# A change to a kernel

A Trainium2 kernel in raw Bass. Each change is traced through the code before it is run; then its result is given, and at the end why.

## The inputs

From the reference program:

~~~python
D_MODEL = 1024
BATCH = 1
SEQ = 256
DEPTH = 2
N_MIXERS = 3
D_PLE = 256
NORM_EPS = 1e-6
Q_BLOCK = 128
NEG_INF = -1e30
MLA_HEADS = 16
MLA_Q_RANK = 384
MLA_KV_RANK = 256
MLA_NOPE = 64
MLA_ROPE = 32
MLA_V = 64
ROPE_THETA = 10000.0
DIL_PATTERNS = ((128, 1), (512, 4), (2048, 16))
DIL_GROUPS = len(DIL_PATTERNS)
DIL_HEADS = 16
DIL_HEAD_DIM = 64
REL_BUCKETS = 32
REL_MAX_DIST = 2048
FOX_HEADS = 16
FOX_HEAD_DIM = 64
D_FF = -(-8 * D_MODEL // (3 * 256)) * 256
HEAD_DIM = 64
N_MIX_HEADS = D_MODEL // HEAD_DIM
CONV_WIDTH = D_MODEL // 4
CONV_GROUPS = CONV_WIDTH // HEAD_DIM
RET_HEADS = (N_MIX_HEADS - CONV_GROUPS) // 2
MOBA_HEADS = N_MIX_HEADS - CONV_GROUPS - RET_HEADS
RET_WIDTH = RET_HEADS * HEAD_DIM
MOBA_WIDTH = MOBA_HEADS * HEAD_DIM
IN_COLS = 4 * RET_WIDTH + 3 * MOBA_WIDTH + 3 * CONV_WIDTH
CONV_K = 3
RET_CHUNK = 128
MOBA_BLOCK = 256
MOBA_TOPK = 3
MOBA_Q_CHUNK = 16
REL_MAX_DIST_2 = 128
ROPE_BASE = 10000.0
DN_ALPHA = (2.0 * DEPTH) ** 0.25
def setup_inputs(seed=0):
    out = dict(first_inputs(seed))
    for name, value in second_inputs(seed + 1).items():
        if name != "x":
            out[name + "_2"] = value
    return out
def setup_inputs(seed=0):
    import zlib
    import numpy as np
    out = dict(_drawn_inputs(seed))
    spreads = {}
    factors = {'rel_bias_2': 4.709}
    for name, (base, spread) in spreads.items():
        noise = np.random.default_rng([zlib.crc32(name.encode()), seed]).standard_normal(out[name].shape)
        drawn = base * np.exp(spread * noise) if base else spread * noise
        out[name] = jnp.asarray(drawn.astype(out[name].dtype))
    for name, factor in factors.items():
        out[name] = (out[name] * factor).astype(out[name].dtype)
    return out
~~~

## The kernel

This version passes the check below. Parts that the changes do not touch are left out, as marked.

~~~python
from contextlib import ExitStack, contextmanager
import math
import numpy as np
import concourse.bass as bass
from concourse import mybir
F32 = mybir.dt.float32
F32R = mybir.dt.float32r
I32 = mybir.dt.int32
BF16 = mybir.dt.bfloat16
ALU = mybir.AluOpType
ACT = mybir.ActivationFunctionType
AX = mybir.AxisListType
P = 128
SEQ = 256
TB = SEQ // P
D = 1024
KT = D // P
D_FF = 2816
# ... lines 19 to 27 stand in the diff
MLA_A = MLA_Q + MLA_KV + ROPE
MLA_HD = NOPE + ROPE
MLA_GROUP = 4
MLA_STEPS = 16 // MLA_GROUP
DIL = ((128, 1), (512, 4), (2048, 16))
NG = len(DIL)
PAIRS = 8
HD = 64
RH = 6
RW = RH * HD
BUCKETS = 32
CAUSAL_W = P + 2 * P
SPAN = 3 * P
NEG = -1e30
RMS_EPS, LN_EPS = 1e-6, 1e-5
ALPHA = 4.0 ** 0.25
MLA_WIDTHS = (3 * MLA_GROUP * MLA_HD, 2 * MLA_GROUP * NOPE, 2 * MLA_GROUP * MLA_V)
DIL_WIDTHS = (W, W, W, 3 * 384, 3 * 384, 2 * 384)
PROJ_N, FFN_OUT_N = KT // 2, FT // 2
TAIL1 = PROJ_N + FT + FFN_OUT_N + PROJ_N + 1
TAIL2 = PROJ_N + FT + FFN_OUT_N
MIX2_WIDTHS = (W,) * 9 + (3 * 384, 3 * 384, 2 * 384) + (W,) * 3
STAGES = (
    ("w_mla_a", 1, (W, W, W)),
    ("w_mla_heads", MLA_STEPS, MLA_WIDTHS),
    ("w_tail0", TAIL1 // GROUP, (W,) * GROUP),
    ("w_dil", PAIRS, DIL_WIDTHS),
    ("w_tail1", TAIL1 // GROUP, (W,) * GROUP),
    ("w_mix2", 1, MIX2_WIDTHS),
    ("w_tail2", TAIL2 // GROUP, (W,) * GROUP), ("w_tail2b", 1, (W,) * (TAIL2 % GROUP)),
    ("w_mix3", 1, MIX2_WIDTHS),
    ("w_tail3", TAIL2 // GROUP, (W,) * GROUP), ("w_tail3b", 1, (W,) * (TAIL2 % GROUP)),
)
CHUNKS = sum(n * len(ws) for _, n, ws in STAGES)
C_MLA_A = 0
C_MLA = 3
C_TAIL0 = C_MLA + MLA_STEPS * 3
C_DIL = C_TAIL0 + TAIL1
C_TAIL1 = C_DIL + PAIRS * 6
C_L2 = C_TAIL1 + TAIL1
C_L3 = C_L2 + len(MIX2_WIDTHS) + TAIL2
FIRST = (C_TAIL0, C_TAIL1, C_L2 + len(MIX2_WIDTHS), C_L3 + len(MIX2_WIDTHS))
C_WO = FIRST
C_IN = tuple(c + PROJ_N for c in FIRST)
C_OUT = tuple(c + FT for c in C_IN)
C_GATE = tuple(c + FFN_OUT_N for c in C_OUT[:2])
C_PROJ = tuple(c + PROJ_N for c in C_GATE)
C_MIX = (C_MLA_A, C_DIL, C_L2, C_L3)
TURN_TILES = (8, 5, 8, 8, 8, 8, 8, 8, 3, 8, 8, 3, 8)
(T_MLA, T_MLA_C, T_FFN0, T_PLE0, T_DIL, T_FFN1, T_PLE1,
 T_MIX2, T_RET2, T_FFN2, T_MIX3, T_RET3, T_FFN3) = range(len(TURN_TILES))
T_FFN = (T_FFN0, T_FFN1, T_FFN2, T_FFN3)
TURN_HALVES = tuple((n + 3) // 4 for n in TURN_TILES)
TURN_BANKS = tuple(TB * n for n in TURN_HALVES)
BANKS_BEFORE = tuple(sum(TURN_BANKS[:t]) for t in range(len(TURN_TILES)))
TURN_AT = {T_MLA_C: (0, 1, 2, 7), T_PLE0: (2, 3, 4, 5), T_FFN0: (7, 0, 1, 2), T_DIL: (0, 1, 2, 3), T_FFN1: (5, 6, 7, 2), T_MIX2: (0, 1, 2, 3),
           T_FFN2: (4, 5, 2, 3), T_FFN3: (4, 5, 2, 3),
           T_RET2: (6, 7), T_RET3: (6, 7)}
Y_AT = {("wo", 0): (3, 5), ("wo", 1): (0, 3), ("out", 0): (0, 6)}
# ... lines 87 to 93 stand in the diff
R_AT = {T_FFN0: 7, T_DIL: 7, T_FFN1: 0}
BIAS_AT = (0, 1, 2, 7)
GAINED = (T_MLA, T_MLA_C, T_FFN0, T_DIL, T_FFN1)
YS = (("wo", 0), ("out", 0), ("proj", 0), ("wo", 1), ("out", 1), ("proj", 1), ("wo", 2), ("out", 2), ("wo", 3), ("out", 3))
def turn_at(t):
    return TURN_AT.get(t, (4, 5, 6, 7))
def turn_parts(t, tb):
    for k in range(TURN_HALVES[t]):
        b = tb * TURN_HALVES[t] + k
        yield b, turn_at(t)[b], range(4 * k, min(4 * k + 4, TURN_TILES[t]))
def y_at(name, l):
    return Y_AT.get((name, l), (0, 2))
def y_chunk(name, l):
    return {"wo": lambda: C_WO[l] + PROJ_N, "out": lambda: C_OUT[l] + FFN_OUT_N, "proj": lambda: C_PROJ[l] + 1}[name]() - 1
def rows_of(t):
    return TB * (t - T_FFN0)
def build(nc, x, pT, positions, inv_freq, gain_fm, gain_rows, onehot, rel_table, rel_table_2, causal, decay,
          ret_cos, ret_sin, ffn_conv, mix_conv, identity, weights, out):
    heads_all = NG * 16 + RH
    bias_rows = nc.dram_tensor("bias_rows", [heads_all, SPAN], F32, kind="Internal").ap()
    bias_tiles = nc.dram_tensor("bias_tiles", [heads_all, P, 2 * P], F32, kind="Internal").ap()
    ctx = ExitStack()
    with ctx:
        def sb(name, shape, dt=F32, at=ctx):
            return at.enter_context(nc.sbuf_tensor(name, shape, dt))
        def sem(name):
            return ctx.enter_context(nc.semaphore(name))
        with ExitStack() as part:
            raw = sb("raw", [P, SLOTS, W], F32, part)
        w_lo = sb("w_lo", [P, SLOTS, W], F32R)
        w_hi = sb("w_hi", [P, SLOTS, W], F32R)
        h = sb("h", [P, TB, D])
        t1 = sb("t1", [P, TB, D])
        xt_hi = sb("xt_hi", [P, KT, SEQ], F32R)
        xt_lo = sb("xt_lo", [P, KT, SEQ], F32R)
        ot_hi = sb("ot_hi", [P, KT, SEQ], F32R)
        ot_lo = sb("ot_lo", [P, KT, SEQ], F32R)
        p_raw = sb("p_raw", [P, 2, 2, SEQ])
        gbuf = sb("gbuf", [P, 2, D])
        ident = sb("ident", [P, P])
        mask = sb("mask", [P, CAUSAL_W])
        gains = sb("gains", [P, len(GAINED), KT])
        fconv = sb("fconv", [P, 2, FT, 3])
        mconv = sb("mconv", [P, 2, 2, 3])
        rcos = sb("rcos", [P, TB, HD // 2])
# ... lines 139 to 159 left out
        with ExitStack() as part:
            ht_hi = sb("ht_hi", [P, FT, SEQ], F32R, part)
            ht_lo = sb("ht_lo", [P, FT, SEQ], F32R, part)
# ... lines 163 to 202 left out
        psum = ctx.enter_context(nc.psum_tensor("psum", [P, 8, BANK], F32))
# ... lines 204 to 213 left out
        landed = [sem(f"landed{s}") for s in range(SLOTS)]
        hi_split = sem("hi_split")
        lo_split = sem("lo_split")
        chunk_used = sem("chunk_used")
# ... lines 218 to 234 left out
        rows_copied = sem("rows_copied")
# ... lines 236 to 238 left out
        r_turned = sem("r_turned")
# ... lines 240 to 312 left out
        def _(sp):
            def load_x(tb):
                sp.dma_start(h[:, tb, :], x[tb * P:(tb + 1) * P, :]).then_inc(x_in[tb], 16)
            def stream(name, i, u, c):
                width = STAGE_WIDTHS[name][u]
                off = sum(STAGE_WIDTHS[name][:u])
                if c >= SLOTS:
                    sp.wait_ge(chunk_used, c - SLOTS + 1)
                src = weights[name][i, :, off:off + width]
                sp.dma_start(raw[:, c % SLOTS, 0:width], src).then_inc(landed[c % SLOTS], 16)
# ... lines 323 to 349 left out
        def _(pool):
            for c, width in enumerate(WIDTHS):
                s = c % SLOTS
                pool.wait_ge(hi_split, c + 1)
                nc.gpsimd.tensor_tensor(w_lo[:, s, 0:width], raw[:, s, 0:width], w_hi[:, s, 0:width].bitcast(F32),
                                        ALU.subtract).then_inc(lo_split, 1)
        @block.tensor
        def _(pe):
            def mm(dst, lhsT, rhs, start, stop):
                return nc.tensor.matmul(dst, lhsT, rhs, start=start, stop=stop)
            def split_x(dst, x_hi, x_lo, hi, lo, start, stop):
                mm(dst, x_hi, hi, start, False)
                mm(dst, x_hi, lo, False, False)
                return mm(dst, x_lo, hi, False, stop)
            def split_w(dst, hi, lo, x_hi, x_lo, start, stop):
                mm(dst, hi, x_hi, start, False)
                mm(dst, hi, x_lo, False, False)
                return mm(dst, lo, x_hi, False, stop)
            def chunk(c, cols):
                pe.wait_ge(lo_split, c + 1)
                s = c % SLOTS
                n = W // cols
                return (w_hi[:, s, 0:n * cols].rearrange("p (k n) -> p k n", n=cols),
                        w_lo[:, s, 0:n * cols].rearrange("p (k n) -> p k n", n=cols))
            def arrive(t, tb, kt):
                if t is not None and kt % 4 == 0:
                    pe.wait_ge(xt_ready, BANKS_BEFORE[t] + tb * TURN_HALVES[t] + kt // 4 + 1)
            def rows_product(c, cols, kts, lhs, banks, first, last, t=None):
                hi, lo = chunk(c, cols)
                for tb in range(TB):
                    tok = slice(tb * P, (tb + 1) * P)
                    for j, kt in enumerate(kts):
                        arrive(t, tb, kt)
                        ins = split_x(banks[tb], lhs[0][:, kt, tok], lhs[1][:, kt, tok], hi[:, j, :], lo[:, j, :],
                                      first and j == 0, last and j == len(kts) - 1)
                ins.then_inc(chunk_used, 1)
            def begin(t, cs, cols, part):
                last = len(cs) - 1
                views = []
                for k, c in enumerate(cs):
                    if k == last:
                        turn_block(t, 1)
                    views.append(chunk(c, cols))
# ... lines 393 to 399 stand in the diff
                    firsts, bank = ROWS_AT[t][0], ROWS_AT[t][tb][k]
                    if tb == 1 and bank in firsts:
                        pe.wait_ge(rows_copied, TB * BEGUN_BEFORE[t] + firsts.index(bank) + 1)
                    for kt in range(KT):
                        arrive(t, tb, kt)
                        ins = split_x(psum[:, bank, 0:2 * P], xt_hi[:, kt, tok], xt_lo[:, kt, tok],
                                      hi[:, kt, :], lo[:, kt, :], kt == 0, kt == KT - 1)
                    ins.then_inc(chunk_used if tb == 1 else rows_made, 1)
                views = []
                for k in range(held):
                    if k == held - 1:
# ... lines 411 to 419 stand in the diff
                            at = half * SEQ + tb * P
# ... lines 421 to 427 stand in the diff
                    f = slice(half * P, (half + 1) * P)
                    for kt in range(KT):
                        ins = split_w(psum[:, bank, half * SEQ:(half + 1) * SEQ], hi[:, kt, f], lo[:, kt, f],
                                      xt_hi[:, kt, :], xt_lo[:, kt, :], kt == 0, kt == KT - 1)
                ins.then_inc(chunk_used, 1)
            def wide_chunk(c, m, n, lhs, at, down=False):
                hi, lo = chunk(c + m, D)
                for tb in range(TB):
                    ins = wide_block(tb, m, hi, lo, n, lhs, at, down)
                ins.then_inc(chunk_used, 1)
            def wide_block(tb, m, hi, lo, n, lhs, at, down=False, midway=None):
                tok = slice(tb * P, (tb + 1) * P)
                dst = [psum[:, at[tb] + nb, :] for nb in range(2)]
                col = [slice(nb * BANK, (nb + 1) * BANK) for nb in range(2)]
                for j in range(2):
                    if midway is not None and j == 1:
                        midway()
                    start, stop = m + j == 0, m == n - 1 and j == 1
                    kt = 2 * (n - 1 - m if down else m) + j
                    a_hi, a_lo = lhs[0][:, kt, tok], lhs[1][:, kt, tok]
                    for nb in range(2):
                        mm(dst[nb], a_hi, hi[:, j, col[nb]], start, False)
                    for nb in range(2):
                        mm(dst[nb], a_hi, lo[:, j, col[nb]], False, False)
                    for nb in range(2):
                        ins = mm(dst[nb], a_lo, hi[:, j, col[nb]], False, stop)
                return ins
            def wide_end(c, n, lhs, at, then, late, down=False, ready=lambda k: None):
                first = n - HOLD
                views = []
                for k in range(HOLD):
                    views.append(chunk(c + first + k, D))
                    ready(k)
                    ins = wide_block(0, first + k, *views[k], n, lhs, at, down)
                ins.then_inc(y0_ready, 1)
                for k, view in enumerate(views):
                    if k == HOLD - 1 and then is not None:
                        turn_early = lambda: turn_block(then, 0)
                        if not late:
                            turn_early()
                        ins = wide_block(1, first + k, *view, n, lhs, at, down, turn_early if late else None)
                    else:
                        ins = wide_block(1, first + k, *view, n, lhs, at, down)
                    ins.then_inc(chunk_used, 1)
            def turn_block(t, tb, src=h):
                pe.wait_ge(rows_ready, rows_of(t) + tb + 1)
                turn_tiles(t, tb, src)
            def turn_tiles(t, tb, src):
                for b, bank, kts in turn_parts(t, tb):
                    for n, kt in enumerate(kts):
                        ins = nc.tensor.transpose(psum[:, bank, n * P:(n + 1) * P], src[:, tb, kt * P:(kt + 1) * P], ident[:, :])
                    ins.then_inc(turned, 1)
            def turn_r(count, t):
                pe.wait_ge(r_ready, count)
                for tb in range(TB):
                    ins = mm(psum[:, R_AT[t], tb * P:(tb + 1) * P], rstd[:, tb:tb + 1].to_broadcast([P, P]), ident[:, :], True, True)
                ins.then_inc(r_turned, 1)
# ... lines 485 to 497 stand in the diff
                pe.wait_ge(hidden_ready, l * FT + FT)
                wide_end(C_OUT[l], FFN_OUT_N, (ht_hi, ht_lo), y_at("out", l), (T_PLE0, T_PLE1, T_MIX3, None)[l], l >= 2)
            ot = (ot_hi, ot_lo)
            def wo(l, m):
                wide_chunk(C_WO[l], m, PROJ_N, ot, y_at("wo", l), l >= 2)
            def wo_part(l, m):
                hi, lo = chunk(C_WO[l] + m, D)
                return lambda tb, midway=None: wide_block(tb, m, hi, lo, PROJ_N, ot, y_at("wo", l), False, midway)
            def ple(l, t, then):
                gate_at, proj_at = (0, 2), (4, 6)
                def gate_part(m, hi, lo, tb):
                    arrive(t, tb, 0)
                    arrive(t, tb, 4)
                    return wide_block(tb, m, hi, lo, PROJ_N, xt, gate_at)
                begin(t, range(C_GATE[l], C_GATE[l] + 3), D, gate_part)
                gate3 = chunk(C_GATE[l] + 3, D)
                wide_block(0, 3, *gate3, PROJ_N, xt, gate_at).then_inc(gate0_ready, 1)
                pe.wait_ge(p_ready, l + 1)
                proj = chunk(C_PROJ[l], D)
                wide_block(0, 0, *proj, 1, ot, proj_at).then_inc(y0_ready, 1)
                wide_block(1, 3, *gate3, PROJ_N, xt, gate_at).then_inc(chunk_used, 1)
                turn_block(then, 0)
                wide_block(1, 0, *proj, 1, ot, proj_at).then_inc(chunk_used, 1)
            pe.wait_ge(ident_in, 16)
            for tb in range(TB):
                pe.wait_ge(x_in[tb], 16)
                turn_tiles(T_MLA, tb, h)
            for half in range(2):
                rows_product(half, BANK, range(4 * half, 4 * half + 4), xt,
                             [psum[:, 0, :], psum[:, 2, :]], half == 0, half == 1, T_MLA)
            rows_product(2, MLA_A - BANK, range(KT), xt,
                         [psum[:, 1, 0:MLA_A - BANK], psum[:, 3, 0:MLA_A - BANK]], True, True)
            pe.wait_ge(a_copied, TB)
            for tb in range(TB):
                turn_tiles(T_MLA_C, tb, a_rows)
            gq, gk = MLA_GROUP * MLA_HD, MLA_GROUP * NOPE
            def mla_gemm(at, t=None):
                c = C_MLA + 3 * at
                rows_product(c, gq, range(3), xt, [psum[:, 3, 0:gq], psum[:, 4, 0:gq]], True, True, t)
                if t is not None:
# ... lines 538 to 623 left out
            wo3(1, lambda: turn_block(T_FFN0, 0)).then_inc(chunk_used, 1)
            ffn(0)
            ple(0, T_PLE0, T_DIL)
            def d_tiles(u, pair):
# ... lines 628 to 631 left out
                tiles_product(C_DIL + 6 * pair + u, u % 2)
            def d_values(n, pair):
# ... lines 634 to 636 left out
                rows_product(C_DIL + 6 * pair + 3 + n, 3 * P, kts, xt, [psum[:, 3, 0:3 * P], psum[:, 4, 0:3 * P]],
# ... lines 638 to 644 left out
                for g in range(NG):
                    q, k = dqk[rows, par, g, 0, :], dqk[rows, par, g, 1, :]
                    mm(psum[:, 5, g * P:(g + 1) * P], q[:, 0:P], k[:, 0:P], True, True)
                    ins = mm(flat[:, 6 * BANK + g * SEQ:6 * BANK + (g + 1) * SEQ], q[:, P:SEQ], k[:, :], True, True)
                ins.then_inc(d_scored, 1)
            def d_turn(pair, hh):
                pe.wait_ge(d_exped, 4 * pair + 2 * hh + 2)
                for j in range(3 * NG):
                    ins = nc.tensor.transpose(flat[:, 5 * BANK + j * P:5 * BANK + (j + 1) * P],
                                              prob1[:, j * P:(j + 1) * P], ident[:, :])
                ins.then_inc(d_turned, 1)
            def d_values_sum(pair, par):
                pe.wait_ge(d_pt, 2 * pair + 2)
                pe.wait_ge(d_copied, pair + 1)
                if pair > 0:
                    pe.wait_ge(d_ready, pair)
                pe.wait_ge(d_inverted, 2 * pair + 2)
                for qb in range(2):
                    spread(2, SEQ + qb * P, qb, 0)
                for g in range(NG):
                    for hh in range(2):
                        rows = slice(64 * hh, 64 * hh + 64)
                        mm(psum[rows, 2, 0:P], dv[:, par, 0, g, hh, :], probT1[:, hh, g, :], g == 0, g == NG - 1)
                for g in range(NG):
                    for kb in range(2):
                        for hh in range(2):
                            rows = slice(64 * hh, 64 * hh + 64)
                            ins = mm(psum[rows, 2, P:SEQ], dv[:, par, kb, g, hh, :], probT1[:, hh, NG + 2 * g + kb, :],
                                     g == 0 and kb == 0, g == NG - 1 and kb == 1)
                ins.then_inc(d_summed, 1)
            def d_step(pair):
                par, nxt = pair % 2, pair + 1
                d_scores(pair, par, 0)
                d_tiles(0, nxt)
                d_turn(pair, 0)
                d_tiles(1, nxt)
                d_scores(pair, par, 1)
                d_tiles(2, nxt)
                d_turn(pair, 1)
                d_values(0, nxt)
# ... lines 685 to 692 stand in the diff
            for pair in range(PAIRS - 1):
                d_step(pair)
            last = PAIRS - 1
            d_scores(last, 1, 0)
            pe.wait_ge(d_ready, 2)
            pe.wait_ge(d_copied, PAIRS)
            wo(1, 0)
            d_turn(last, 0)
            pe.wait_ge(d_ready, 4)
            wo1 = wo_part(1, 1)
            wo1(0)
            d_scores(last, 1, 1)
            pe.wait_ge(d_ready, 6)
            wo2 = wo_part(1, 2)
            wo2(0)
            d_turn(last, 1)
            wo1(1).then_inc(chunk_used, 1)
            d_values_sum(last, 1)
            pe.wait_ge(d_ready, PAIRS)
            wo3 = wo_part(1, 3)
            wo3(0).then_inc(y0_ready, 1)
            wo2(1).then_inc(chunk_used, 1)
            wo3(1, lambda: turn_block(T_FFN1, 0)).then_inc(chunk_used, 1)
            ffn(1)
            ple(1, T_PLE1, T_MIX2)
            for l in (2, 3):
                n = l - 2
                c = C_MIX[l]
                t = (T_MIX2, T_MIX3)[n]
                def mix_bank(b, tb):
                    return psum[:, b % 2 + 2 * tb, :]
                def mix_part(k, hi, lo, tb):
                    b, half = divmod(k, 2)
                    arrive(t, tb, 4 * half)
                    tok = slice(tb * P, (tb + 1) * P)
                    for j in range(4):
                        kt = 4 * half + j
                        ins = split_x(mix_bank(b, tb), xt_hi[:, kt, tok], xt_lo[:, kt, tok], hi[:, j, :], lo[:, j, :],
                                      kt == 0, kt == KT - 1)
                    return ins
# ... lines 733 to 811 left out
        @block.scalar
        def _(act):
            def hi_part(c):
                s = c % SLOTS
                act.wait_ge(landed[s], 16 * (c // SLOTS + 1))
                width = WIDTHS[c]
                nc.scalar.activation(w_hi[:, s, 0:width], raw[:, s, 0:width], ACT.Copy).then_inc(hi_split, 1)
            begun = [0]
            def ahead(c, lead=2):
                while begun[0] < min(c + lead + 1, CHUNKS):
                    hi_part(begun[0])
                    begun[0] += 1
            def turn_hi_block(t, dst, tb):
                tok = slice(tb * P, (tb + 1) * P)
                for b, at, kts in turn_parts(t, tb):
                    act.wait_ge(turned, BANKS_BEFORE[t] + b + 1)
                    for n, kt in enumerate(kts):
                        src = psum[:, at, n * P:(n + 1) * P]
                        if t in GAINED:
                            ins = nc.scalar.activation(dst[:, kt, tok], src, ACT.Copy, scale=table_of(gains, GAINED, t, kt))
                    if t not in GAINED:
                        ins = nc.scalar.activation(dst[:, kts.start:kts.stop, tok],
                                                   psum[:, at, 0:len(kts) * P].rearrange("p (k t) -> p k t", t=P), ACT.Copy)
                    ins.then_inc(turned_hi, 1)
            def squares(tb, src, col, n=D, at=0):
                return nc.scalar.activation(unused[tb][:, at:at + src.shape[-1]], src, ACT.Square, scale=n ** -0.5,
                                            accum_out=stat[:, col:col + 1])
            def h_squares(tb):
                squares(tb, h[:, tb, :], 2 * TB + tb).then_inc(h_squared, 1)
            def y_squares(y, tb):
                if tb == 0:
                    act.wait_ge(y0_ready, YS.index(y) + 1)
                else:
                    act.wait_ge(chunk_used, y_chunk(*y) + 1)
                rows = y_rows(y, tb)
                for half in range(2):
                    squares(tb, rows[:, half * BANK:(half + 1) * BANK], 2 * tb + half, at=half * BANK).then_inc(squared, 1)
            def border(t, y, c, normed):
                held = BEGUN.get(t, 0)
                for tb in range(TB):
                    if y is not None:
# ... lines 853 to 860 stand in the diff
                        act.wait_ge(rows_ready, rows_of(t) + tb + 1)
                        h_squares(tb)
                ahead(c + 1, LEAD)
                copy_rows(t, 0, range(max(held - 2, 0), held))
                ahead(c + 2, LEAD)
                copy_rows(t, 1, range(held))
            def copy_rows(t, tb, ks):
                for k in ks:
                    if tb == 0:
                        act.wait_ge(rows_made, BEGUN_BEFORE[t] + k + 1)
                    else:
                        act.wait_ge(chunk_used, FIRST_OF[t] + k + 1)
                    nc.scalar.activation(first_rows[:, k, tb, :], psum[:, ROWS_AT[t][tb][k], 0:2 * P],
                                         ACT.Copy).then_inc(rows_copied, 1)
            def load_gain(row, slot):
                act.dma_start(gbuf[:, slot, :], gain_rows[row:row + 1, :].to_broadcast([P, D])).then_inc(g_in[slot], 16)
            def ffn(l):
                func = ACT.Silu if l < 2 else ACT.Gelu
                ahead(C_IN[l], LEAD)
                for u in range(FT):
                    act.wait_ge(conv_ready, l * FT + u + 1)
                    nc.scalar.activation(gate[:, u % LANES, :], conv[:, u % LANES, :], func).then_inc(gate_ready, 1)
                    ahead(C_IN[l] + u + 1, LEAD)
                if l < 2:
                    nc.scalar.activation(ot_hi[:, 0:2, :], p_raw[:, l], ACT.Copy).then_inc(p_hi_ready, 1)
                else:
                    load_norm(2 * (l - 2) + 1)
                for m in range(1, FFN_OUT_N - 1):
                    ahead(C_OUT[l] + m, LEAD)
                last = C_OUT[l] + FFN_OUT_N - 1
                if l < 2:
                    border((T_PLE0, T_PLE1)[l], ("out", l), last, False)
                elif l == 2:
                    border(T_MIX3, None, last, False)
            def load_norm(count):
                act.wait_ge(rows_ready, rows_of((T_FFN2, T_MIX3, T_FFN3)[count - 1]) + TB)
                for slot in range(2):
                    load_gain(4 + 2 * count + slot, slot)
            def ple(l, then):
                for m in range(PROJ_N):
                    ahead(C_GATE[l] + m, LEAD)
# ... lines 902 to 908 left out
                border(then, None, C_PROJ[l], then == T_DIL)
            ahead(-2)
# ... lines 911 to 913 left out
            ahead(-1)
# ... lines 915 to 917 left out
            ahead(0)
            load_gain(0, 0)
            load_gain(1, 1)
            for c in range(1, 3):
                ahead(c)
# ... lines 923 to 940 left out
            def mla_heads(at, between=None, after=None):
                c = C_MLA + 3 * at
                ahead(c)
# ... lines 944 to 964 left out
                ahead(c + 1)
# ... lines 966 to 995 left out
            ahead(C_MLA + 2)
# ... lines 997 to 1003 left out
            ahead(C_MLA + 5)
# ... lines 1005 to 1008 left out
            for step in range(1, MLA_STEPS - 1):
# ... lines 1010 to 1012 left out
                ahead(C_MLA + 3 * step + 5)
                mla_out(step)
            last = MLA_STEPS - 1
            ahead(C_WO[0])
            mla_exp(last)
            ahead(C_WO[0] + 1)
            mla_pT(last)
            ahead(C_WO[0] + 1, LEAD)
            mla_out(last)
            ahead(C_WO[0] + 2, LEAD)
            border(T_FFN0, ("wo", 0), C_WO[0] + 3, True)
            load_gain(2, 0)
            ffn(0)
            ple(0, T_DIL)
# ... lines 1027 to 1035 left out
            def d_chunk(u, pair):
                ahead(C_DIL + 6 * pair + u)
            def d_copy(pair):
                par = pair % 2
                act.wait_ge(chunk_used, C_DIL + 6 * pair + 6)
# ... lines 1041 to 1059 left out
                d_chunk(0, nxt)
                d_exp(pair, 0)
                d_chunk(1, nxt)
                d_pcopy(pair, 0)
                d_chunk(2, nxt)
                d_exp(pair, 1)
                d_chunk(3, nxt)
                d_pcopy(pair, 1)
                d_chunk(4, nxt)
                d_out(pair)
                d_chunk(5, nxt)
                d_copy(nxt)
            act.wait_ge(tiles_stored, 16)
            load_dbias(0, 0)
            for u in range(6):
                d_chunk(u, 0)
            act.wait_ge(r_ready, 3)
            d_copy(0)
            for pair in range(PAIRS - 1):
                d_step(pair)
            last = PAIRS - 1
            d_exp(last, 0)
            ahead(C_WO[1])
            d_pcopy(last, 0)
            ahead(C_WO[1] + 1)
            d_exp(last, 1)
            d_pcopy(last, 1)
            ahead(C_WO[1] + 1, LEAD)
            d_out(last)
            ahead(C_WO[1] + 2, LEAD)
            border(T_FFN1, ("wo", 1), C_WO[1] + 3, True)
            load_gain(4, 0)
            ffn(1)
            ple(1, T_MIX2)
            load_gain(5, 1)
            for l in (2, 3):
                n = l - 2
                c = C_MIX[l]
                act.wait_ge(rows_ready, rows_of((T_MIX2, T_MIX3)[n]) + TB)
                m_src = bias_tiles[NG * 16:, :, :].rearrange("h q k -> q h k")
                act.dma_start(mbias[:, :, near], m_src[:, :, P:2 * P]).then_inc(mbias_in, 16)
# ... lines 1101 to 1108 stand in the diff
                        src = psum[:, b % 2 + 2 * tb, :]
                        if b < 2:
                            ins = nc.scalar.activation(ret[:, tb, b * BANK:(b + 1) * BANK], src, ACT.Copy)
                        else:
                            nc.scalar.activation(ret[:, tb, 2 * BANK:3 * RW], src[:, 0:split], ACT.Copy)
# ... lines 1114 to 1140 stand in the diff
                nc.scalar.activation(probT2[:, 16:18, :].rearrange("p j q -> p (j q)"), psum[:, 1, 0:SEQ],
                                     ACT.Copy).then_inc(m_pt, 1)
                nc.scalar.activation(probT2[:, 0:16, :].rearrange("p j q -> p (j q)"), flat[:, 4 * BANK:],
                                     ACT.Copy).then_inc(m_pt, 1)
                act.wait_ge(ret_centered, n + 1)
                nc.scalar.activation(t1[:, :, RW:2 * RW], psum[:, 2:4, 0:RW], ACT.Square).then_inc(ret_squared, 1)
                ahead(c + 14, LEAD)
                if n == 1:
                    load_norm(2)
                act.wait_ge(m_summed, n + 1)
                nc.scalar.activation(ot_hi[:, 3:6, :].rearrange("p j t -> p (j t)"), flat[:, 4 * BANK:4 * BANK + 3 * SEQ],
                                     ACT.Copy).then_inc(m_hi, 1)
                ahead(C_WO[l], LEAD)
                for tb in range(TB):
                    turn_hi_block((T_RET2, T_RET3)[n], ot_hi, tb)
                for m in range(1, PROJ_N - 1):
                    ahead(C_WO[l] + m, LEAD)
                border(T_FFN[l], None, C_WO[l] + PROJ_N - 1, False)
                ffn(l)
        @block.vector
        def _(dve):
            v = nc.vector
            steps = [0, None, 0]
            def step(ins):
                steps[0] += 1
                ins.then_inc(dve_step, 1)
                dve.wait_ge(dve_step, steps[0] if steps[1] is None else steps[0] + steps[1] * steps[2])
            @contextmanager
            def loop(n, per):
                begin = steps[0]
                with dve.Fori(0, n) as i:
                    steps[1:] = [i, per]
                    yield i
                assert steps[0] - begin == per, (steps[0] - begin, per)
                steps[0] = begin + per * n
                steps[1:] = [None, 0]
            def rsqrt_begin(rounds):
                for a, y, half, w in rounds:
                    v.tensor_scalar(half, a, -0.5, None, ALU.mult)
                    ins = v.tensor_scalar(w.bitcast(I32), a.bitcast(I32), 1, None, ALU.logical_shift_right)
                step(ins)
# ... lines 1182 to 1212 left out
            def r_rows(rb, count, t):
                dve.wait_ge(r_turned, count)
                step(v.tensor_copy(rb[:, :], psum[:, R_AT[t], 0:SEQ]))
# ... lines 1216 to 1257 left out
            def ffn(l):
                def tile(u, i):
                    bank = psum[:, FFN_AT[l] + u % LANES, :]
                    j = u if i is None else u + LANES + LANES * i
                    if i is None and j < BEGUN[T_FFN[l]]:
                        dve.wait_ge(rows_turned, BEGUN_BEFORE[T_FFN[l]] + j + 1)
                    else:
                        dve.wait_ge(chunk_used, C_IN[l] + j + 1)
# ... lines 1266 to 1276 left out
                    dve.wait_ge(gate_ready, l * FT + j + 1)
# ... lines 1278 to 1283 left out
                full = FT // LANES
# ... lines 1285 to 1289 left out
                for u in range(full * LANES, FT):
# ... lines 1291 to 1294 left out
            def ple(l, then):
                for tb in range(TB):
# ... lines 1297 to 1301 left out
                    turn_lo_block(then, xt_hi, xt_lo, tb)
# ... lines 1303 to 1407 left out
            add_rms_y(("wo", 0), 0, 1, T_FFN0)
            rms_r()
            r_rows(rb_ffn, 1, T_FFN0)
            ffn(0)
            add_rms_y(("out", 0), 1, 1, T_PLE0)
            ple(0, T_DIL)
            rms_r()
            r_rows(rb_dil, 2, T_DIL)
            def d_qk(u, par, pair, begun=False):
                if begun:
                    dve.wait_ge(rows_turned, BEGUN_BEFORE[T_DIL] + u + 1)
                else:
                    dve.wait_ge(chunk_used, C_DIL + 6 * pair + u + 1)
                v.tensor_tensor(dqk[:, par, u], psum[:, u % 2, :].rearrange("p (a t) -> p a t", a=2),
                                rb_dil[:, :].unsqueeze(1).to_broadcast([P, 2, SEQ]), ALU.mult).then_inc(dqk_copied, 1)
            def d_step(pair, par, loads, ahead=True):
                dve.wait_ge(dbias_in[par], 16 * 4 * loads)
                for hh in range(2):
# ... lines 1426 to 1434 left out
                    if ahead:
# ... lines 1436 to 1444 left out
            for u in range(NG):
                d_qk(u, 0, 0, u < BEGUN[T_DIL])
# ... lines 1447 to 1451 left out
            add_rms_y(("wo", 1), 0, 2, T_FFN1)
            rms_r()
            r_rows(rb_ffn, 3, T_FFN1)
            ffn(1)
            add_rms_y(("out", 1), 1, 2, T_PLE1)
            ple(1, T_MIX2)
            for l in (2, 3):
# ... lines 1459 to 1535 left out
                layer_norm(("out", l), 4 + 2 * n, T_MIX3 if l == 2 else None)
# ... lines 1537 to 1588 left out
def pack(a):
# ... lines 1590 to 1600 left out
    rounds = lambda chunks: [chunks[i:i + GROUP] for i in range(0, len(chunks) // GROUP * GROUP, GROUP)]
    for l, w_o in ((0, a["mla_w_o"][0]), (1, a["dil_w_o"][0])):
        out[f"w_tail{l}"] = rounds(wide(w_o) + paired(a["ffn_w_in"][l], FT, 0, D_FF) + wide(a["ffn_w_out"][l])
                                   + wide(a["ple_w_gate"][l]) + wide(a["ple_w_proj"][l]))
    wd = a["dil_w_qkv"][0]
    steps = []
    for i in range(PAIRS):
        at = lambda g, kind: (3 * g + kind) * D + i * P
        vcols = np.concatenate([np.arange(at(g, 2), at(g, 2) + P) for g in range(NG)])
        steps.append([paired(wd, 1, at(g, 0), at(g, 1))[0] for g in range(NG)] + by_three(wd, vcols))
    out["w_dil"] = steps
    for l in (2, 3):
        w = a["w_in_2"][l - 2]
        mq, cb = 4 * RW, 7 * RW
        chunks = [tile(w, range(4 * hf, 4 * hf + 4), slice(b * BANK, (b + 1) * BANK)) for b in range(3) for hf in range(2)]
        chunks += paired(w, 3, mq, mq + RW) + by_three(w, slice(mq + 2 * RW, mq + 3 * RW))
        chunks += [tile(w, range(0, KT), slice(cb + b * 2 * P, cb + (b + 1) * 2 * P)) for b in (1, 2, 0)]
        out[f"w_mix{l}"] = [chunks]
        rest = wide(a["w_out_2"][l - 2])[::-1] + paired(a["w_up_2"][l - 2], FT, 0, D_FF) + wide(a["w_down_2"][l - 2])
        out[f"w_tail{l}"] = rounds(rest)
        out[f"w_tail{l}b"] = [rest[len(rest) // GROUP * GROUP:]]
    return {name: np.stack([np.concatenate(it, axis=1) for it in its]) for name, its in out.items()}
def kernel(**inputs):
    import concourse.bacc as bacc
    from concourse.bass_utils import run_bass_kernel_spmd
    a = {name: np.asarray(v) for name, v in inputs.items()}
    feat = lambda g: g.reshape(-1, P).T
    ones = np.ones((P, KT), np.float32)
    norm_g = a["norm_g"]
    c_gain = np.concatenate([feat(a["mla_q_norm"][0]), feat(a["mla_kv_norm"][0]), ones[:, 0:3]], axis=1)
    by_turn = {T_MLA: feat(norm_g[0, 0]), T_MLA_C: c_gain, T_FFN0: feat(norm_g[0, 2]),
               T_DIL: feat(norm_g[1, 0]), T_FFN1: feat(norm_g[1, 2])}
    arrays = constants()
    arrays["x"] = a["x"][0]
    arrays["pT"] = np.ascontiguousarray(a["p"][:, 0].transpose(0, 2, 1).reshape(2, 2, P, SEQ).transpose(2, 0, 1, 3))
    arrays["positions"] = np.ascontiguousarray(a["positions"][0].reshape(TB, P).T)
    arrays["gain_fm"] = np.stack([by_turn[t] for t in GAINED], axis=1)
    arrays["gain_rows"] = np.stack([norm_g[0, 1], norm_g[0, 3], norm_g[1, 1], norm_g[1, 3]] + [
        a[n][l] for l in range(2) for n in ("ln1_g_2", "ln1_b_2", "ln2_g_2", "ln2_b_2")])
    arrays["rel_table"] = a["rel_bias"]
    arrays["rel_table_2"] = a["rel_bias_2"]
# ... lines 1642 to 1648 stand in the diff
    streams = {name: dram(name, v) for name, v in weights.items()}
    out = nc.dram_tensor("out", [SEQ, D], F32, kind="ExternalOutput").ap()
    build(nc, weights=streams, out=out, **aps)
    got = run_bass_kernel_spmd(nc, [{**arrays, **weights}], core_ids=[0])
    return got.results[0]["out"].reshape(1, SEQ, D)
~~~

## The check

Each version is built for the chip and then run in the instruction-level simulator with its race detector on. The run must end, and the outputs must be finite and agree with the reference within bounds. A version can fail by a data race, a semaphore race, a deadlock, NaN or inf, wrong values, a read of memory that it has not written, or a refusal by the build. The simulator fills memory that was never written with NaN and refuses most reads of bytes that still belong to an earlier tile. The race detector takes semaphore waits and drains, with what follows from them, as order. Queue order serves between TensorE's matmuls and transposes, except in the row-tile case below; on another engine it does not order a compute instruction's write after an earlier compute instruction's read, whatever the distance. It also counts as data races, when nothing orders them, two engines on one PSUM bank and 32-partition quadrant, reads included; two matmuls from different row tiles of one tiling mode into one bank and quadrant; and two Pool instructions in which different Q7 cores both read or both write the same 16 partitions, the cores being counted from each operand's start partition. A wait on an engine's compute instruction covers its earlier compute instructions. Most reads of SBUF or PSUM bytes last written under another tensor's name are refused, padding included.

## Change 1, to the kernel above

~~~diff
--- before.py
+++ after.py
@@ -19,9 +19,9 @@
 FT = D_FF // P
 BANK = 512
 W = 2048
-SLOTS = 5
+SLOTS = 6
 GROUP = 6
-LEAD = 3
+LEAD = 4
 HOLD = 3
 LANES = 4
 MLA_Q, MLA_KV, NOPE, ROPE, MLA_V = 384, 256, 64, 32, 64
@@ -87,7 +87,6 @@
 FFN_AT = (2, 4, 4, 4)
 ROWS_AT = {T_FFN0: ((3, 4, 7), (5, 6, 0)), T_DIL: ((4, 5), (6, 7)), T_FFN1: ((0, 1, 5), (4, 3, 0)),
            T_FFN2: ((0, 1, 6, 7), (4, 5, 0, 1)), T_FFN3: ((0, 1, 6, 7), (4, 5, 0, 1))}
-FOUR_BEGUN = (T_MIX2, T_FFN2, T_MIX3, T_FFN3)
 BEGUN = {t: len(at[0]) for t, at in ROWS_AT.items()}
 BEGUN_BEFORE = {t: sum(BEGUN[u] for u in ROWS_AT if u < t) for t in ROWS_AT}
 FIRST_OF = {T_FFN0: C_IN[0], T_DIL: C_DIL, T_FFN1: C_IN[1], T_FFN2: C_IN[2], T_FFN3: C_IN[3]}
@@ -393,7 +392,7 @@
                     part(k, *views[k], 0)
                 for k, view in enumerate(views):
                     part(k, *view, 1).then_inc(chunk_used, 1)
-            def begin_tiles(t, c, bank0):
+            def begin_tiles(t, c, bank0, then):
                 held = BEGUN[t]
                 def part(k, hi, lo, tb):
                     tok = slice(tb * P, (tb + 1) * P)
@@ -411,9 +410,7 @@
                         turn_block(t, 1)
                     views.append(chunk(c + k, 2 * P))
                     part(k, *views[k], 0)
-                for k in range(held):
-                    part(k, *views[k], 1)
-                for k in range(held):
+                def turn_back(k):
                     pe.wait_ge(rows_copied, TB * BEGUN_BEFORE[t] + held + k + 1)
                     for half in range(2):
                         for tb in range(TB):
@@ -421,7 +418,12 @@
                             ins = nc.tensor.transpose(psum[:, bank0 + k, at:at + P],
                                                       first_rows[:, k, tb, half * P:(half + 1) * P], ident[:, :])
                     ins.then_inc(rows_turned, 1)
-                return held
+                for k in range(held):
+                    part(k, *views[k], 1)
+                    if k > 0:
+                        turn_back(k - 1)
+                then()
+                turn_back(held - 1)
             def tiles_product(c, bank):
                 hi, lo = chunk(c, 2 * P)
                 for half in range(2):
@@ -485,13 +487,18 @@
             xt = (xt_hi, xt_lo)
             def ffn(l):
                 t = T_FFN[l]
-                held = begin_tiles(t, C_IN[l], FFN_AT[l])
-                if l < 2:
-                    turn_r((2, 4)[l], t)
-                for u in range(held, FT):
+                held = BEGUN[t]
+                def hidden_tile(u):
                     if u >= LANES:
                         pe.wait_ge(hidden_ready, l * FT + u - LANES + 1)
                     tiles_product(C_IN[l] + u, FFN_AT[l] + u % LANES)
+                def then():
+                    if l < 2:
+                        turn_r((2, 4)[l], t)
+                    hidden_tile(held)
+                begin_tiles(t, C_IN[l], FFN_AT[l], then)
+                for u in range(held + 1, FT):
+                    hidden_tile(u)
                 for m in range(FFN_OUT_N - HOLD):
                     pe.wait_ge(hidden_ready, l * FT + 2 * m + 2)
                     wide_chunk(C_OUT[l], m, FFN_OUT_N, (ht_hi, ht_lo), y_at("out", l))
@@ -685,8 +692,7 @@
                 d_values_sum(pair, par)
                 d_values(1, nxt)
                 d_values(2, nxt)
-            begin_tiles(T_DIL, C_DIL, 0)
-            turn_r(3, T_DIL)
+            begin_tiles(T_DIL, C_DIL, 0, lambda: turn_r(3, T_DIL))
             d_tiles(2, 0)
             for n in range(3):
                 d_values(n, 0)
@@ -853,8 +859,6 @@
                         y_squares(y, tb)
                     if tb == 1:
                         ahead(c, LEAD)
-                        if t in FOUR_BEGUN:
-                            ahead(c + 1, LEAD)
                         copy_rows(t, 0, range(held - 2))
                     turn_hi_block(t, xt_hi, tb)
                     if normed:
@@ -1101,8 +1105,8 @@
                 act.dma_start(mbias[:, :, far], m_src).then_inc(mbias_in, 16)
                 act.dma_start(dec[:, :, :], decay).then_inc(dec_in, 16)
                 for b in range(3):
-                    ahead(c + 2 * b)
-                    ahead(c + 2 * b + 1)
+                    ahead(c + 2 * b, LEAD - 1)
+                    ahead(c + 2 * b + 1, LEAD - 1)
                     act.wait_ge(chunk_used, c + 2 * b + 2)
                     split = 3 * RW - 2 * BANK
                     for tb in range(TB):
@@ -1114,27 +1118,27 @@
                             ins = nc.scalar.activation(ret[:, tb, 3 * RW:], src[:, split:], ACT.Silu)
                     ins.then_inc(ret_copied, 1)
                 for b in range(3):
-                    ahead(c + 6 + b)
+                    ahead(c + 6 + b, LEAD - 1)
                     act.wait_ge(chunk_used, c + 7 + b)
                     ins = nc.scalar.activation(mqk[:, b].rearrange("p a t -> p (a t)"), psum[:, 5 + b, :], ACT.Copy)
                 ins.then_inc(mqk_copied, 1)
-                ahead(c + 9)
+                ahead(c + 9, LEAD - 1)
                 act.wait_ge(ret_turned, n + 1)
                 nc.scalar.activation(rqk[:, :, :].rearrange("p f t -> p (f t)"), flat[:, 2 * BANK:2 * BANK + RH * SEQ],
                                      ACT.Copy).then_inc(rqk_ready, 1)
-                ahead(c + 10)
-                ahead(c + 11)
+                ahead(c + 10, LEAD - 1)
+                ahead(c + 11, LEAD - 1)
                 act.wait_ge(chunk_used, c + 12)
                 for tb in range(TB):
                     ins = nc.scalar.activation(mvr[:, tb, :, :].rearrange("p h d -> p (h d)"), psum[:, tb, 0:RW], ACT.Copy)
                 ins.then_inc(mv_copied, 1)
-                ahead(c + 12)
+                ahead(c + 12, LEAD - 1)
                 act.wait_ge(m_maxed, n + 1)
                 for m in range(2 * RH):
                     part = sc2[:, m % RH, near if m < RH else far]
                     ins = nc.scalar.activation(part, part, ACT.Exp, bias=nmax[:, m:m + 1], accum_out=rsum[:, m:m + 1])
                 ins.then_inc(m_exped, 1)
-                ahead(c + 13)
+                ahead(c + 13, LEAD - 1)
                 act.wait_ge(chunk_used, c + 14)
                 nc.scalar.activation(cv[:, 1].rearrange("p f t -> p (f t)"), psum[:, 1, :], ACT.Copy).then_inc(cv_copied, 1)
                 act.wait_ge(m_turned, n + 1)
@@ -1642,7 +1646,8 @@
     arrays["ffn_conv"] = np.ascontiguousarray(a["ffn_conv_w_2"].reshape(2, 3, FT, P).transpose(3, 0, 2, 1))
     arrays["mix_conv"] = np.ascontiguousarray(a["conv_w_2"].reshape(2, 3, 2, P).transpose(3, 0, 2, 1))
     weights = pack(a)
-    nc = bacc.Bacc("TRN2", target_bir_lowering=False, num_devices=1)
+    nc = bacc.Bacc("TRN2", target_bir_lowering=False, num_devices=1,
+                   dynamic_dma_scratch_size=1024)
     def dram(name, array):
         return nc.dram_tensor(name, list(array.shape), mybir.dt.from_np(array.dtype), kind="ExternalInput").ap()
     aps = {name: dram(name, v) for name, v in arrays.items()}
~~~

### Trace

1. The diff, in order.
- SLOTS 5→6 and LEAD 3→4: `raw`, `w_lo`, `w_hi`, `landed`, and the `chunk_used` wait in `stream`.
- FOUR_BEGUN is removed, with its extra `ahead(c + 1, LEAD)` in `border`.
- `begin_tiles` takes `then`. `turn_back(k-1)` now follows `part(k,·,1)`, and `then()` stands before `turn_back(held-1)`. This touches `rows_copied`, `rows_turned` and banks bank0+k.
- `ffn`: `turn_r` and the hidden tile `held` move into `then`.
- DIL: `turn_r(3, T_DIL)` moves into `then`.
- `border`: the extra lead is gone.
- Mix layers: leads of LEAD-1 = 3 replace 2.
- `bacc.Bacc` gets `dynamic_dma_scratch_size=1024`.

2. Space. One slot is 2048 × 4 = 8192 B in each tensor. `raw` lives in a closed `part` stack, so `w_lo` takes its bytes, and Pool writes the residual in place. Growth is therefore two slots, 16384 B. The Trainium skill's SBUF page gives 16 KiB per partition as the descriptor scratch on trn2. Cutting that to 1024 B gives back 15360 B, leaving a net 1024 B. The other tensors are partly left out, so the total cannot be formed. The printed DMAs are issued from SP and ACT, and the SWDGE ring is not needed by them. Nothing printed shows a refusal.

3. Slot reuse. Does a new chunk overwrite one in use? Chunk 6 goes to slot 0 after `wait_ge(chunk_used, 1)`, chunk 7 to slot 1 after 2, and chunk c generally after c-5. `hi_part(6)` waits for `landed[0] >= 32`; that DMA was issued only after chunk 0 was used. Pool follows `hi_split`, and PE follows `lo_split`. The modulus and wait both use SLOTS, so they move together.

4. Does the larger lead deadlock ACT? In `ffn` the last loop trip is m = FFN_OUT_N-2, which reaches chunk last+3. Its DMA needs `chunk_used >= last-2`, meaning chunk last-3 used. HOLD = 3 keeps last-2, last-1 and last unused, and last-3 is released before `wide_end`. In `ple`, m = 3 reaches C_GATE+7, which needs C_GATE+1 used. PE reaches that through `begin`, whose turn was served by the preceding `border`. No cycle shows.

5. Does removing FOUR_BEGUN starve T_FFN2? Held is 4, with chunks C_IN to C_IN+3. `border` has c = C_IN-1, and `ahead(c, LEAD)` starts up to c+4 = C_IN+3. PE can run all four tb 0 parts. Afterwards `ahead(c+2, LEAD)` reaches C_IN+5, needing `chunk_used >= C_IN`, meaning chunk C_IN-1 used, which precedes `begin_tiles`. Closed. Mix leads of 3: at b = 0, `ahead(c+1, 3)` reaches c+4, needing chunk c-2 used, which belongs to the preceding layer. At c+13 it reaches c+16, needing c+10 used; ACT had already waited for c+12's count. Closed.

6. `turn_back(k)` waits for `rows_copied >= TB*BEGUN_BEFORE[t] + held + k + 1`. ACT first copies all tb 0 rows, then tb 1 in order k, each after `chunk_used >= FIRST_OF[t]+k+1`. T_FFN0 has BEGUN_BEFORE 0 and held 3. `turn_back(0)` waits for 4, `turn_back(1)` for 5, `turn_back(2)` for 6. Each needs a part already issued, so PE does not wait on its own later work.

7. Banks of `turn_back`. T_FFN0 writes banks 2, 3, 4, while tb 1 rows lie in 5, 6, 0. The tb 0 rows in 3, 4, 7 are all copied at count 3. T_FFN1 writes 4, 5, 6. Bank 4 held tb 1 row 0, copied at the count that `turn_back(0)` awaits, and bank 5 held tb 0 row 2. T_FFN2 writes 4, 5, 6, 7: tb 1 rows 0 and 1 are awaited by the matching calls, and banks 6 and 7 held tb 0 rows. These orders stand.

8. What does `then()` write before the last `rows_copied` wait? For T_FFN0, `R_AT` is bank 7, a tb 0 row, already copied. Hidden tile 3 goes to bank 2+3 = 5, which held tb 1 row 0, awaited at 4. T_FFN1's hidden tile 3 goes to bank 7. For T_FFN2, tile 4 goes to bank 4, after `hidden_ready >= 2*FT+1`; tile 0's turn was issued earlier. Its DVE lines are partly left out, but its printed waits concern only tile 0. The tile writes close.

9. T_DIL differs. `ROWS_AT[T_DIL] = ((4, 5), (6, 7))`, held 2, bank0 0. PE now runs part(0,1) into bank 6, part(1,1) into bank 7, and `turn_back(0)`. BEGUN_BEFORE is 3, so this waits for `rows_copied >= 6+2+0+1 = 9`: two tb 0 copies and tb 1 row 0. Next `turn_r(3, T_DIL)` writes `psum[:, R_AT[t], ...]`, and `R_AT[T_DIL]` is 7. Only afterwards does `turn_back(1)` wait for 10, the signal that ACT finished reading bank 7, columns 0:256. The matmuls write those same columns.

10. Does `r_ready >= 3` supply the missing order? ACT issues `h_squares(1)` inside `border`, before `copy_rows(t, 1, range(held))`. DVE runs `ple(0, T_DIL)`, then `rms_r()`, then `r_rows`. The internals of `rms_r` are partly left out, but its inputs are the squares of h, which precede the copy on ACT. DVE's first printed wait tied to these rows is on `rows_turned` in `d_qk`, after `r_rows`. Nothing printed connects `r_ready` 3 with `rows_copied` 10. Count 9 proves only row 0, and ACT's FIFO places row 1's read after it. The old order had the wait for 10 before `turn_r`.

11. T_FFN1 repeats it. The tb 1 banks are (4, 3, 0), `R_AT` is 0, and BEGUN_BEFORE is 5. `turn_back(1)` waits for 10+3+1+1 = 15, while row 2's copy out of bank 0 is count 16. `turn_r(4, T_FFN1)` writes bank 0 between them.

12. Effect. PE writes a bank that ACT may be reading. The Trainium skill's PSUM page says engines must be kept apart by bank and quadrant, with no arbitration by the chip. The detector needs no actual overlap, only missing order. Wrong values in `first_rows` could follow, but the unordered pair is there on every schedule. Space and deadlock remain weaker possibilities. The forecast is a data race, first at T_DIL on bank 7, then at T_FFN1 on bank 0.

Verdict before the run: it fails with a data race (chance of passing: 7 in 100).

### Result

The version failed with a data race.

~~~text
PsumBankConflict: PSUM bank conflict (core 0): Activation READ(psum) and the earlier PE WRITE(psum) both use PSUM bank 7, partitions 0-31, and nothing orders them: the earlier instruction is PE instruction #2218 and engine Activation is only synchronized with PE instructions through #2212.
Prior Instruction I-3477 :  PE Matmult out=[dt.float32@psum_set+3712:[[4096, 128], [1, 128]]] in=[dt.float32@ident_set:[[128, 128], [1, 128]], dt.float32@rstd_set+1:[[12, 128], [0, 128]]] start_tensor_calc=True stop_tensor_calc=True tile_size=(128, 128) tile_position=(0, 0)  update:S[r_turned]++1
Current Instruction I-11939 : ACT Activation wait:S[chunk_used]>=59 out=[dt.float32@t1_set+768:[[2048, 128], [1, 256]]] in=[dt.float32@psum_set+3584:[[4096, 128], [1, 256]], 0, 1, 0] func=ActivationFunctionType.Copy  update:S[rows_copied]++1
~~~

## Trying a fix

Step 9 found it. Offset 3712 is bank 7, column 128, the tb 1 matmul of `turn_r(3, T_DIL)`; `chunk_used` 59 is C_DIL + 2, row 1's copy. Step 11 names the same slip in bank 0. The vector needs a bank whose copy was already awaited.

~~~diff
--- before.py
+++ after.py
@@ -91,5 +91,5 @@
 BEGUN_BEFORE = {t: sum(BEGUN[u] for u in ROWS_AT if u < t) for t in ROWS_AT}
 FIRST_OF = {T_FFN0: C_IN[0], T_DIL: C_DIL, T_FFN1: C_IN[1], T_FFN2: C_IN[2], T_FFN3: C_IN[3]}
-R_AT = {T_FFN0: 7, T_DIL: 7, T_FFN1: 0}
+R_AT = {T_FFN0: 7, T_DIL: 5, T_FFN1: 1}
 BIAS_AT = (0, 1, 2, 7)
 GAINED = (T_MLA, T_MLA_C, T_FFN0, T_DIL, T_FFN1)
~~~

Banks 5 and 1 held tb 0 rows, whose copies are covered by the waits for 9 and 15, so `turn_r` may precede the last `turn_back`. Writer and reader both use `R_AT`. Later users, the scores in bank 5 and the down product in bank 1, depend on DVE results made after `r_rows`. Left-out users of these banks and a second fault hidden behind the first remain risks; no count or space total changes. Chance of passing: 84 in 100.

The patched version passed the check.

The run shows that the whole kernel passes the check with `R_AT` at 5 and 1; the patched version was not run on a chip. The patch cures the fault: it adds no wait and keeps `turn_r` ahead of the last `turn_back`, so it gives up nothing of the change. No run tested the T_FFN1 entry alone. The forecast's order for the scores in bank 5 rests partly on left-out lines of `d_scores`.

## Why change 1 failed

The deciding rule is in the check and the Trainium skill's PSUM page: two engines on one bank and quadrant need an order. Before the change, `begin_tiles` waited for all its `rows_copied` counts before `turn_r`, and that protected these lines. By that page a chip does not arbitrate, and PE could also overwrite rows not yet copied, so a chip could raise a collision error or give wrong values. This was not run.

The trace in hindsight. Step 9 decided the verdict and holds, and the counts of step 11 hold; the run stopped earlier, so the T_FFN1 fault was not shown by a run, and the patched version avoids it with bank 1. Step 10 rested partly on the left-out body of `rms_r`; the message confirms that nothing orders the pair. The pass of the patched version settles the open space total of step 2 and the deadlock question of steps 4 and 5 for the simulator, since slots, scratch and leads are the same there.

To carry over. When a PSUM write is moved ahead of the last of several counted waits, check which bank it targets and whether the counts already awaited cover the last copy out of that bank, or another wait puts the write after it, for every caller's bank table.
